# PEER query projection moved to split reduced-precision products, with the scratch buffers of the routing and selected-expert paths relocated

A Trainium2 kernel in raw Bass, reviewed for correctness before it was run.

## The reference

~~~python
import math
import jax, jax.numpy as jnp
from jax import lax
import numpy as np
D_MODEL = 1024
BATCH = 1
SEQ = 512
DEPTH = 1
HEAD_DIM = 64
ATTN_HEADS = 8
ATTN_KV_HEADS = 2
ATTN_WIDTH = ATTN_HEADS * HEAD_DIM
KV_WIDTH = ATTN_KV_HEADS * HEAD_DIM
WINDOW = 128
BLOCK = 128
RWKV_HEADS = 8
RWKV_WIDTH = RWKV_HEADS * HEAD_DIM
MIX_WIDTH = ATTN_WIDTH + RWKV_WIDTH
DECAY_LORA = 64
ICLR_LORA = 64
GATE_LORA = 128
ATTN_COLS = ATTN_WIDTH + 2 * KV_WIDTH
RWKV_COLS = 3 * RWKV_WIDTH + DECAY_LORA + ICLR_LORA + GATE_LORA
IN_COLS = ATTN_COLS + RWKV_COLS
PEER_HEADS = 8
PEER_NKEYS = 128
PEER_EXPERTS = PEER_NKEYS * PEER_NKEYS
PEER_QDIM = 256
PEER_HALF = PEER_QDIM // 2
PEER_TOPK = 16
PEER_CHUNK = 128
LN_EPS = 1e-5
GN_EPS = 64e-5
kernel_name = 'hymba_swa_sink_rwkv7_peer_deepnorm_adaln'
def _layer_norm(x, g, b):
    xf = x.astype(jnp.float32)
    mu = jnp.mean(xf, axis=-1, keepdims=True)
    var = jnp.mean(jnp.square(xf - mu), axis=-1, keepdims=True)
    return ((xf - mu) * lax.rsqrt(var + LN_EPS)).astype(x.dtype) * g + b
def _sliding_window_sink_attention(q, k, v, sink):
    B, S, H, Dh = q.shape
    KV = k.shape[2]
    G = H // KV
    NB = S // BLOCK
    qb = q.reshape(B, NB, BLOCK, KV, G, Dh)
    kb = k.reshape(B, NB, BLOCK, KV, Dh)
    vb = v.reshape(B, NB, BLOCK, KV, Dh)
    prev = lambda t: jnp.concatenate([jnp.zeros_like(t[:, :1]), t[:, :-1]], axis=1)
    kw = jnp.concatenate([prev(kb), kb], axis=2)
    vw = jnp.concatenate([prev(vb), vb], axis=2)
    s = jnp.einsum('bnqkgd,bnjkd->bnkgqj', qb, kw).astype(jnp.float32) * (Dh ** -0.5)
    qpos = jnp.arange(BLOCK)[:, None] + BLOCK
    kpos = jnp.arange(2 * BLOCK)[None, :]
    dist = qpos - kpos
    allowed = (dist >= 0) & (dist < WINDOW)
    valid = (jnp.arange(NB)[:, None] * BLOCK - BLOCK + kpos) >= 0
    mask = allowed[None, :, :] & valid[:, None, :]
    s = jnp.where(mask[None, :, None, None, :, :], s, -jnp.inf)
    sink_l = sink.astype(jnp.float32).reshape(KV, G)[None, None, :, :, None, None]
    m = jnp.maximum(jnp.max(s, axis=-1, keepdims=True), sink_l)
    p = jnp.exp(s - m)
    p = p / (jnp.sum(p, axis=-1, keepdims=True) + jnp.exp(sink_l - m))
    o = jnp.einsum('bnkgqj,bnjkd->bnqkgd', p.astype(v.dtype), vw)
    return o.reshape(B, S, H * Dh)
def _rwkv7_time_mix(p, mu, w0, w2, a0, a2, g2, k_k, k_a, r_k, lnx_g, lnx_b):
    B, S, _ = p.shape
    p_prev = jnp.pad(p, ((0, 0), (1, 0), (0, 0)))[:, :-1]
    p = p + (p_prev - p) * mu
    o0 = RWKV_WIDTH
    r = p[..., 0:o0]
    k = p[..., o0:2 * o0]
    v = p[..., 2 * o0:3 * o0]
    wd = p[..., 3 * o0:3 * o0 + DECAY_LORA]
    ad = p[..., 3 * o0 + DECAY_LORA:3 * o0 + DECAY_LORA + ICLR_LORA]
    gd = p[..., 3 * o0 + DECAY_LORA + ICLR_LORA:]
    w_log = -jax.nn.softplus(-(w0 + jnp.tanh(wd) @ w2)) - 0.5
    decay = jnp.exp(-jnp.exp(w_log.astype(jnp.float32)))
    a = jax.nn.sigmoid(a0 + ad @ a2)
    g = jax.nn.sigmoid(gd) @ g2
    hs = lambda t: t.reshape(B, S, RWKV_HEADS, HEAD_DIM)
    r, k, v, a, decay = hs(r), hs(k), hs(v), hs(a), hs(decay)
    kk = hs(k.reshape(B, S, RWKV_WIDTH) * k_k).astype(jnp.float32)
    kk = kk * lax.rsqrt(jnp.maximum(jnp.sum(kk * kk, axis=-1, keepdims=True), 1e-24))
    k = k * (1.0 + (a - 1.0) * hs(jnp.broadcast_to(k_a, (B, S, RWKV_WIDTH))))
    f32 = jnp.float32
    tm = lambda t: jnp.moveaxis(t.astype(f32), 1, 0)
    xs = (tm(r), tm(decay), tm(k), tm(v), tm(-kk), tm(kk * a.astype(f32)))
    def step(state, inp):
        r_t, w_t, k_t, v_t, na_t, b_t = inp
        sa = jnp.einsum('bhvk,bhk->bhv', state, na_t)
        state = state * w_t[:, :, None, :] + sa[..., None] * b_t[:, :, None, :] + v_t[..., None] * k_t[:, :, None, :]
        return state, jnp.einsum('bhvk,bhk->bhv', state, r_t)
    state0 = jnp.zeros((B, RWKV_HEADS, HEAD_DIM, HEAD_DIM), f32)
    _, ys = lax.scan(step, state0, xs)
    y = jnp.moveaxis(ys, 0, 1)
    mean = jnp.mean(y, axis=-1, keepdims=True)
    var = jnp.mean(jnp.square(y - mean), axis=-1, keepdims=True)
    y = ((y - mean) * lax.rsqrt(var + GN_EPS)).reshape(B, S, RWKV_WIDTH).astype(p.dtype) * lnx_g + lnx_b
    bonus = jnp.sum(r * k * r_k, axis=-1, keepdims=True) * v
    return (y + bonus.reshape(B, S, RWKV_WIDTH)) * g
def _peer(h, wq, subkeys, U, V):
    B, S, D = h.shape
    T = B * S
    hf = h.reshape(T, D)
    q = (hf @ wq).reshape(T, PEER_HEADS, 2, PEER_HALF)
    s = jnp.einsum('thcd,hcnd->thcn', q, subkeys).astype(jnp.float32)
    sv, si = lax.top_k(s, PEER_TOPK)
    cand = sv[:, :, 0, :, None] + sv[:, :, 1, None, :]
    cidx = si[:, :, 0, :, None] * PEER_NKEYS + si[:, :, 1, None, :]
    fv, fpos = lax.top_k(cand.reshape(T, PEER_HEADS, PEER_TOPK * PEER_TOPK), PEER_TOPK)
    fidx = jnp.take_along_axis(cidx.reshape(T, PEER_HEADS, PEER_TOPK * PEER_TOPK), fpos, axis=-1)
    gates = jax.nn.softmax(fv, axis=-1).astype(h.dtype)
    def chunk(args):
        xc, ic, gc = args
        u = jnp.take(U, ic, axis=0)
        act = jax.nn.gelu(jnp.einsum('chkd,cd->chk', u, xc), approximate=False)
        vv = jnp.take(V, ic, axis=0)
        return jnp.einsum('chk,chkd->cd', gc * act, vv)
    nc = T // PEER_CHUNK
    y = lax.map(chunk, (hf.reshape(nc, PEER_CHUNK, D),
                        fidx.reshape(nc, PEER_CHUNK, PEER_HEADS, PEER_TOPK),
                        gates.reshape(nc, PEER_CHUNK, PEER_HEADS, PEER_TOPK)))
    return y.reshape(B, S, D)
def setup_inputs(seed: int = 0) -> dict:
    key = jax.random.key(seed)
    ks = jax.random.split(key, 32)
    L, D = DEPTH, D_MODEL
    beta = (8.0 * DEPTH) ** -0.25
    nrm = lambda i, shape, sc: jax.random.normal(ks[i], shape, jnp.float32) * sc
    uni = lambda i, shape, lo, hi: jax.random.uniform(ks[i], shape, jnp.float32, lo, hi)
    return {
        'x': nrm(0, (BATCH, SEQ, D), 1.0),
        'c': nrm(1, (BATCH, D), 1.0),
        'ada_w': nrm(2, (L, D, 6 * D), 0.5 * D ** -0.5),
        'ada_b': nrm(3, (L, 6 * D), 0.02),
        'w_in': nrm(4, (L, D, IN_COLS), D ** -0.5),
        'attn_sink': nrm(5, (L, ATTN_HEADS), 1.0),
        'shift_mu': uni(6, (L, RWKV_COLS), 0.0, 1.0),
        'decay_w0': uni(7, (L, RWKV_WIDTH), -6.0, 1.0),
        'decay_w2': nrm(8, (L, DECAY_LORA, RWKV_WIDTH), 0.5 * DECAY_LORA ** -0.5),
        'iclr_a0': nrm(9, (L, RWKV_WIDTH), 0.5),
        'iclr_a2': nrm(10, (L, ICLR_LORA, RWKV_WIDTH), 0.5 * ICLR_LORA ** -0.5),
        'gate_g2': nrm(11, (L, GATE_LORA, RWKV_WIDTH), GATE_LORA ** -0.5),
        'k_k': 0.85 + nrm(12, (L, RWKV_WIDTH), 0.05),
        'k_a': 1.0 + nrm(13, (L, RWKV_WIDTH), 0.05),
        'r_k': nrm(14, (L, RWKV_HEADS, HEAD_DIM), 0.1),
        'lnx_g': 1.0 + nrm(15, (L, RWKV_WIDTH), 0.05),
        'lnx_b': nrm(16, (L, RWKV_WIDTH), 0.02),
        'w_out': nrm(17, (L, MIX_WIDTH, D), beta * MIX_WIDTH ** -0.5),
        'ln1_g': 1.0 + nrm(18, (L, D), 0.05),
        'ln1_b': nrm(19, (L, D), 0.02),
        'peer_wq': nrm(20, (L, D, PEER_HEADS * PEER_QDIM), D ** -0.5),
        'peer_subkeys': nrm(21, (L, PEER_HEADS, 2, PEER_NKEYS, PEER_HALF), PEER_HALF ** -0.5),
        'peer_u': nrm(22, (L, PEER_EXPERTS, D), D ** -0.5),
        'peer_v': nrm(23, (L, PEER_EXPERTS, D), beta),
        'ln2_g': 1.0 + nrm(24, (L, D), 0.05),
        'ln2_b': nrm(25, (L, D), 0.02),
    }
def reference(x, c, ada_w, ada_b, w_in, attn_sink, shift_mu, decay_w0, decay_w2, iclr_a0, iclr_a2,
              gate_g2, k_k, k_a, r_k, lnx_g, lnx_b, w_out, ln1_g, ln1_b, peer_wq, peer_subkeys,
              peer_u, peer_v, ln2_g, ln2_b):
    B, S, D = x.shape
    alpha = (2.0 * DEPTH) ** 0.25
    cs = jax.nn.silu(c)
    for l in range(DEPTH):
        mod = cs @ ada_w[l] + ada_b[l]
        sh1, sc1, gt1, sh2, sc2, gt2 = [m[:, None, :] for m in jnp.split(mod, 6, axis=-1)]
        h = x * (1.0 + sc1) + sh1
        proj = h @ w_in[l]
        q = proj[..., :ATTN_WIDTH].reshape(B, S, ATTN_HEADS, HEAD_DIM)
        k = proj[..., ATTN_WIDTH:ATTN_WIDTH + KV_WIDTH].reshape(B, S, ATTN_KV_HEADS, HEAD_DIM)
        v = proj[..., ATTN_WIDTH + KV_WIDTH:ATTN_COLS].reshape(B, S, ATTN_KV_HEADS, HEAD_DIM)
        y_attn = _sliding_window_sink_attention(q, k, v, attn_sink[l])
        y_rwkv = _rwkv7_time_mix(proj[..., ATTN_COLS:], shift_mu[l], decay_w0[l], decay_w2[l], iclr_a0[l],
                                 iclr_a2[l], gate_g2[l], k_k[l], k_a[l], r_k[l], lnx_g[l], lnx_b[l])
        y = jnp.concatenate([y_attn, y_rwkv], axis=-1) @ w_out[l]
        x = _layer_norm(alpha * x + gt1 * y, ln1_g[l], ln1_b[l])
        h = x * (1.0 + sc2) + sh2
        y = _peer(h, peer_wq[l], peer_subkeys[l], peer_u[l], peer_v[l])
        x = _layer_norm(alpha * x + gt2 * y, ln2_g[l], ln2_b[l])
    return x
_drawn_inputs = setup_inputs
def setup_inputs(seed=0):
    import zlib
    import numpy as np
    out = dict(_drawn_inputs(seed))
    spreads = {}
    factors = {'ada_b': 3.45,
     'attn_sink': 21.866,
     'decay_w2': 8.0,
     'iclr_a0': 3.979,
     'iclr_a2': 3.739,
     'k_k': 31.046,
     'k_a': 7.782,
     'r_k': 2.736,
     'lnx_g': 8.0,
     'lnx_b': 41.765,
     'ln2_b': 2.812}
    for name, (base, spread) in spreads.items():
        noise = np.random.default_rng([zlib.crc32(name.encode()), seed]).standard_normal(out[name].shape)
        drawn = base * np.exp(spread * noise) if base else spread * noise
        out[name] = __import__('jax').numpy.asarray(drawn.astype(out[name].dtype))
    for name, factor in factors.items():
        out[name] = (out[name] * factor).astype(out[name].dtype)
    return out
~~~

## The kernel before

This version passed the check below.

Parts that the change does not touch are left out, as marked.

~~~python
import concourse.bass as bass
from concourse import mybir
from contextlib import ExitStack
import math
D = 1024
T = 512
P = 128
KD = D // P
NT = T // P
HD = 64
HEADS = 8
PAIRS = HEADS // 2
ATTN_COLS = 768
RW_TILES = 14
CH = 64
NKEYS = 128
TOPK = 16
START = 8
LV = 6
GROUPS = NKEYS // 4
TD = T - P
BLOCKS = 16
TB = TD // BLOCKS
STEPS = TB // 4
ROUTED = 8
SETTLED = 2
SPREAD = ROUTED + SETTLED
LN_EPS = 1e-5
GN_EPS = 64e-5
ALPHA = 2.0 ** 0.25
KAPPA = math.exp(-0.5)
NEG = -1.0e30
# ... lines 33 to 35 left out
ALU = mybir.AluOpType
ACT = mybir.ActivationFunctionType
AX = mybir.AxisListType
R_C, R_ADAB, R_MU, R_W0, R_A0, R_KK, R_KA, R_RK, R_LXG, R_LXB = 0, 8, 56, 70, 74, 78, 82, 86, 90, 94
N_ROWS = 98
# ... lines 41 to 60 left out
def hybrid_layer(nc, x, c, ada_w, ada_b, w_in, attn_sink, shift_mu, decay_w0, decay_w2, iclr_a0, iclr_a2,
# ... lines 62 to 64 left out
    with ctx:
        held, phase = [], [1]
        starters = (nc.sync, nc.scalar, nc.vector, nc.gpsimd, nc.tensor)
        def sem(name):
            held.append(nc.alloc_semaphore(f"{name}_{phase[0]}"))
            starters[len(held) % len(starters)].sem_inc(held[-1], START)
            return held[-1]
        def bare(name):
            held.append(nc.alloc_semaphore(f"{name}_{phase[0]}"))
# ... lines 74 to 79 left out
        def keep(name, shape, dt=F32):
            return ctx.enter_context(nc.sbuf_tensor(name, shape, dt))
        bank = ctx.enter_context(nc.psum_tensor("bank", [P, 8 * 512], F32))
        banks = [bank[:, 512 * i:512 * i + 512] for i in range(8)]
        ident = keep("ident", [P, P])
        par = keep("par", [P, N_ROWS])
        mod = keep("mod", [P, 32])
        gt2 = keep("gt2", [P, D])
        wide = keep("wide", [P, KD, T])
        gt1 = keep("gt1", [P, D])
        x1_kept = nc.dram_tensor("x1_kept", [NT, P, D], F32, kind="Internal").ap()
        gates = nc.dram_tensor("gates", [P, GROUPS, BLOCKS, 4 * TB], F32, kind="Internal").ap()
        scored = nc.dram_tensor("scored", [NKEYS, P, TD], F32, kind="Internal").ap()
        mix = ExitStack()
        mix.__enter__()
        def mk(name, shape, dt=F32):
            return mix.enter_context(nc.sbuf_tensor(name, shape, dt))
# ... lines 97 to 100 left out
        PM = mk("PM", [P, RW_TILES, T])
        yT = wide
        SW = yT[:, 0:4, :]
        CS = yT[:, 4:8, :]
        AI = mk("AI", [P, PAIRS, T])
        GG = mk("GG", [P, PAIRS, T])
        KN = mk("KN", [P, PAIRS, T])
        BO = mk("BO", [P, PAIRS, T])
        PL = mk("PL", [P, PAIRS, T // CH])
        masks = mk("masks", [P, 2, P])
        lvl = mk("lvl", [P, LV, P])
        window = mk("window", [P, 2, 2 * P])
        mean2 = mk("mean2", [P, P])
        sinks = mk("sinks", [P, HEADS])
        emit_projections(nc, banks, sem, locals())
        fresh()
        emit_mixing(nc, banks, sem, locals())
        fresh()
        mix.close()
        hh = keep("hh", [P, KD, TD], F32R)
        hl = keep("hl", [P, KD, TD], F32R)
        urows = [keep(f"urows{s}", [P, D]) for s in range(4)]
        uraw = keep("uraw", [P, KD, P])
        uh = [keep(f"uh{s}", [P, KD, P], F32R) for s in range(2)]
        ul = [keep(f"ul{s}", [P, KD, P], F32R) for s in range(2)]
        act_out = keep("act_out", [P, 4, TD])
        htok = keep("htok", [P, D])
        usel = [keep(f"usel{k}", [P, D]) for k in range(3)] + [uraw[:, :, :].rearrange("p k e -> p (k e)")]
        vsel = [keep(f"vsel{k}", [P, D]) for k in range(4)]
        picks = keep("picks", [P, HEADS * TOPK], U32)
        shares = keep("shares", [P, HEADS * TOPK])
        dots, gel, wsel = (keep(n, [P, 4]) for n in ("dots", "gel", "wsel"))
        h2 = wide
        asked = ExitStack()
        wq = [asked.enter_context(nc.sbuf_tensor(f"wq{c}", [P, KD, P], F32)) for c in range(2)]
        sk = [asked.enter_context(nc.sbuf_tensor(f"sk{c}", [P, P], F32)) for c in range(2)]
        emit_mix_out(nc, banks, sem, locals())
        fresh()
        acc = wide[:, :, :].rearrange("p (t h) d -> p t (h d)", t=NT)
        emit_experts(nc, bank, banks, sem, locals())
def emit_projections(nc, banks, sem, v):
    (x, c, ada_w, ada_b, w_in, shift_mu, decay_w0, decay_w2, iclr_a0, iclr_a2, gate_g2, k_k, k_a, r_k, lnx_g,
     lnx_b) = (v[n] for n in ("x", "c", "ada_w", "ada_b", "w_in", "shift_mu", "decay_w0", "decay_w2", "iclr_a0",
                              "iclr_a2", "gate_g2", "k_k", "k_a", "r_k", "lnx_g", "lnx_b"))
    (ident, par, mod, gt1, gt2, diag2, qT, kT, vtok, PM, SW, CS, AI, GG, KN, BO, PL, masks, lvl, window, mean2,
# ... lines 146 to 149 left out
    with ctx:
        def sb(name, shape, dt=F32):
            return ctx.enter_context(nc.sbuf_tensor(name, shape, dt))
# ... lines 153 to 162 left out
        PD = sb("PD", [P, PAIRS, T])
# ... lines 164 to 252 left out
        def _(pool):
# ... lines 254 to 292 left out
            for p in range(PAIRS):
                pool.wait_ge(cs_scan, START + p + 1)
                pool.tensor_tensor(SW[:, p, :], CS[:, p, :], SW[:, p, :], ALU.subtract).then_inc(csm_up, 1)
            for p in range(PAIRS):
                pool.wait_ge(kp_up, START + p + 1)
# ... lines 298 to 606 left out
def emit_mixing(nc, banks, sem, v):
# ... lines 608 to 611 left out
    with ctx:
        def sb(name, shape, dt=F32):
            return ctx.enter_context(nc.sbuf_tensor(name, shape, dt))
        AR = sb("AR", [P, 2, 4, P])
        Bs, Ks, Vs = (sb(n, [P, 4, P]) for n in ("Bs", "Ks", "Vs"))
        BHs, KHs = (sb(n, [P, 4, P]) for n in ("BHs", "KHs"))
        RH = sb("RH", [P, 2, HEADS, HD])
        vwin = RH[:, 0, 0:4, :].rearrange("p (k a) d -> p k (a d)", k=2)
        VT = sb("VT", [P, HEADS * HD])
        BH, KH = (sb(n, [P, 2, 4, P]) for n in ("BH", "KH"))
        BM, KM = (sb(n, [P, HEADS, 2, P]) for n in ("BM", "KM"))
        PT = sb("PT", [P, HEADS, 2, P])
        NL = [[PT[:, 4 * g + 2 * b:4 * g + 2 * b + 2, :, :].rearrange("p a b c -> p (a b) c") for b in range(2)]
              for g in range(2)]
        DD, DT, XX = ([sb(f"{n}{g}", [P, 4, P]) for g in range(2)] for n in ("DD", "DT", "XX"))
        WW = sb("WW", [P, 2, HEADS, HD])
        QT = sb("QT", [P, 4, P])
        GT, HS = (sb(n, [P, 2, 4, P]) for n in ("GT", "HS"))
        dPL = sb("dPL", [P, 2, 4, P])
        S = [sb(f"S{c}", [P, 4, P]) for c in range(2)]
# ... lines 632 to 634 left out
        SC = KM[:, :, :, :].rearrange("p h u k -> p h (u k)")
        mx, nm, es, rs = (sb(n, [P, HEADS]) for n in ("mx", "nm", "es", "rs"))
        ON = sb("ON", [P, HEADS * HD])
# ... lines 638 to 901 left out
        def _(dve):
# ... lines 903 to 908 left out
            with dve.Fori(0, NT) as n:
                now, before = waits(dve, n)
                chain.enter(n, per)
                step = stepper(dve, chain)
                def mask(bank, dst, name, g, e):
                    dve.tensor_tensor(dst[:, 4 * g + e:4 * g + e + 3:2, :, :].rearrange("p h u t -> p h (u t)"),
                                      banks[bank][:, :].rearrange("p (h u) -> p h u", h=2),
# ... lines 916 to 960 left out
                now("m")
                dve.tensor_tensor(Yc[:, :, :], Y[:, :, :], four(banks[5][:, :]), ALU.subtract)\
                    .then_inc(ev["mc"], 1)
                now("va")
# ... lines 965 to 976 left out
                dve.tensor_scalar(nm[:, :], mx[:, :], -1.0, None, ALU.mult)
                dve.tensor_tensor(es[:, :], sinks[:, :], mx[:, :], ALU.subtract).then_inc(ev["mx"], 1)
                now("root")
                lx = [par[:, r:r + 4].unsqueeze(2).broadcast_to([P, 4, P]) for r in (R_LXG, R_LXB)]
# ... lines 981 to 1000 left out
class Norm:
# ... lines 1002 to 1014 left out
    def centred(self, dve, t, tile, gain):
        return dve.scalar_tensor_tensor(out=tile, in0=tile, scalar=self.mv[t % 2][:, 0:1], in1=gain,
                                        op0=ALU.subtract, op1=ALU.mult)
    def scaled(self, dve, step, t, tile, shift):
        step(dve.reciprocal(self.sd[t % 2][:, :], self.sd[t % 2][:, :]))
# ... lines 1020 to 1027 left out
def emit_mix_out(nc, banks, sem, v):
    (x, w_out, ln1_g, ln1_b, ident, mod, gt1, yT, x1_kept, h2, hh, hl, peer_wq, peer_subkeys, peer_u, wq, sk,
     urows) = (v[n] for n in ("x", "w_out", "ln1_g", "ln1_b", "ident", "mod", "gt1", "yT", "x1_kept", "h2", "hh",
                              "hl", "peer_wq", "peer_subkeys", "peer_u", "wq", "sk", "urows"))
    ctx = ExitStack()
    with ctx:
        def sb(name, shape, dt=F32):
            return ctx.enter_context(nc.sbuf_tensor(name, shape, dt))
# ... lines 1036 to 1049 left out
        def _(sp):
# ... lines 1051 to 1056 left out
            for c in range(2):
                sp.dma_start(wq[c][:, :, :], query_weights(peer_wq)[:, :, c * P:(c + 1) * P]).then_inc(asked_in, 16)
                sp.dma_start(sk[c][:, :], subkey_rows(peer_subkeys)[:, c, :]).then_inc(asked_in, 16)
            for s in range(4):
# ... lines 1061 to 1068 left out
        def _(pe):
# ... lines 1070 to 1091 left out
            turn(NT - 1)
        def split(dve, t):
            cols = slice(t * P, (t + 1) * P)
            dve.wait_ge(h_up, START + 8 * (t + 1))
            dve.tensor_copy(hh[:, :, cols], h2[:, :, cols]).then_inc(hh_up, 1)
            dve.wait_ge(hh_up, START + t + 1)
            dve.tensor_tensor(hl[:, :, cols], h2[:, :, cols], hh[:, :, cols].bitcast(F32), ALU.subtract)\
                .then_inc(hl_up, 1)
        @block.vector
        def _(dve):
# ... lines 1102 to 1111 left out
                                              op0=ALU.mult, op1=ALU.add))
                norm.moments(dve, step, t, x1[:, t, :]).then_inc(var_up, 1)
            def tail(t):
                dve.wait_ge(ln_in, START + 32)
                step(norm.centred(dve, t, x1[:, t, :], lg[:, :]))
                dve.wait_ge(root_up, START + t + 1)
                norm.scaled(dve, step, t, x1[:, t, :], lb[:, :]).then_inc(x1_up, 1)
            for t in range(NT):
                head(t)
                tail(t)
                if t >= 1:
                    split(dve, t - 1)
        @block.scalar
        def _(act):
            for t in range(NT):
                act.wait_ge(var_up, START + t + 1)
                norm.root(act, t).then_inc(root_up, 1)
                for k in range(KD):
                    act.wait_ge(xt_up, START + 2 * t + k // 4 + 1)
                    act.activation(h2[:, k, t * P:(t + 1) * P],
                                   banks[4 + 2 * (t % 2) + k // 4][:, (k % 4) * P:(k % 4 + 1) * P], ACT.Identity,
                                   bias=mod[:, 16 + k:17 + k], scale=mod[:, 24 + k:25 + k]).then_inc(h_up, 1)
class ExpertScores:
    def __init__(self, sem, banks, ident, hh, hl, peer_u, urows, uraw, uh, ul, act_out, scored):
        self.banks, self.ident, self.hh, self.hl = banks, ident, hh, hl
        self.u, self.uraw, self.uh, self.ul, self.out, self.scored = urows, uraw, uh, ul, act_out, scored
        self.u_in = [sem(f"u_in{s}") for s in range(4)]
        self.a_sent = [sem(f"a_sent{s}") for s in range(4)]
# ... lines 1140 to 1158 left out
    def product(self, pe, i, s, late, part=None):
        bank, uh, ul = self.banks[s % 2][:, 0:TD], self.uh[s % 2], self.ul[s % 2]
        if part in (None, 0):
            pe.wait_ge(self.uh_up, START + 8 * i + 2 * s + 2)
            pe.wait_ge(self.gelu_up, START + 4 * i + (s - 1))
        steps = [x for k in range(KD) for x in ((uh, k, self.hh), (uh, k, self.hl))]
        steps += [(ul, k, self.hh) for k in range(KD)]
        for n in range(3 * KD) if part is None else range(12 * part, 12 * part + 12):
            if n == 2 * KD:
                if late:
                    pe.wait_ge(self.bank_out, START + 8 * i + 2 * s + 2)
                    pe.wait_ge(self.ul_up, START + 4 * SPREAD + 1)
                else:
                    pe.wait_ge(self.ul_up, START + 4 * i + s + 1)
            u, k, h = steps[n]
            last = pe.matmul(bank, u[:, k, :], h[:, k, :], start=(n == 0), stop=(n == 3 * KD - 1))
        if part in (None, 1):
            last.then_inc(self.a_up, 1)
    def evacuate(self, act, i, s, late):
        act.wait_ge(self.a_up, START + 4 * i + (s - 1))
        for h in range(2):
            act.wait_ge(self.turned, START + 8 * i + 2 * s + h + 1)
            act.activation(self.uh[s % 2][:, 4 * h:4 * h + 4, :],
                           self.banks[2 + h][:, :].rearrange("p (k e) -> p k e", k=4), ACT.Copy)\
                .then_inc(self.uh_up, 1)
            if late:
                continue
            if h == 0:
                act.wait_ge(self.ul_up, START + 4 * i + s)
            act.activation(self.uraw[:, 4 * h:4 * h + 4, :],
                           self.banks[2 + h][:, :].rearrange("p (k e) -> p k e", k=4), ACT.Copy)\
                .then_inc(self.bank_out, 1)
    def remainder(self, pool, i, s):
        pool.wait_ge(self.bank_out, START + 8 * i + 2 * s + 2)
        pool.wait_ge(self.uh_up, START + 8 * i + 2 * s + 2)
        pool.wait_ge(self.a_up, START + 4 * i + (s - 1))
        pool.tensor_tensor(self.ul[s % 2][:, :, :], self.uraw[:, :, :], self.uh[s % 2][:, :, :].bitcast(F32),
                           ALU.subtract).then_inc(self.ul_up, 1)
    def late_remainder(self, dve, i, s):
        dve.wait_ge(self.a_up, START + 4 * i + (s - 1))
        for h in range(2):
            dve.wait_ge(self.uh_up, START + 8 * i + 2 * s + h + 1)
            dve.tensor_tensor(self.ul[s % 2][:, 4 * h:4 * h + 4, :],
                              self.banks[2 + h][:, :].rearrange("p (k e) -> p k e", k=4),
                              self.uh[s % 2][:, 4 * h:4 * h + 4, :].bitcast(F32), ALU.subtract)\
                .then_inc(self.bank_out, 1)
    def gelu(self, act, i, s):
        act.wait_ge(self.a_up, START + 4 * i + s + 1)
        act.wait_ge(self.a_sent[s], START + 16 * i)
        act.activation(self.out[:, s, :], self.banks[s % 2][:, 0:TD], ACT.Gelu).then_inc(self.gelu_up, 1)
PICKED = HEADS * TOPK
class Picked:
    def __init__(self, nc, sem, bare, peer_u, peer_v, htok, usel, vsel, picks, shares, dots, gel, wsel, ysel):
        self.nc, self.rows = nc, (peer_u[0], peer_v[0])
        self.htok, self.usel, self.vsel, self.picks, self.shares = htok, usel, vsel, picks, shares
        self.dots, self.gel, self.wsel, self.y = dots, gel, wsel, ysel
        self.us_in = [bare(f"us_in{k}") for k in range(4)]
# ... lines 1216 to 1221 left out
    def dot(self, dve, k, n):
        dve.wait_ge(self.us_in[k], 16 * n + 16)
        dve.scalar_tensor_tensor(out=self.usel[k][:, :], in0=self.usel[k][:, :], scalar=1.0, in1=self.htok[:, :],
                                 op0=ALU.mult, op1=ALU.mult, accum_out=self.dots[:, k % 4:k % 4 + 1])\
            .then_inc(self.dot_up, 1)
# ... lines 1227 to 1248 left out
def emit_experts(nc, bank, banks, sem, v):
    (htok, usel, vsel, picks, shares, dots, gel, wsel, ysel) = (
        v[n] for n in ("htok", "usel", "vsel", "picks", "shares", "dots", "gel", "wsel", "gt1"))
    (peer_wq, peer_subkeys, peer_u, peer_v, ln2_g, ln2_b, ident, h2, hh, hl, gates, scored, x1_kept, gt2, out, acc,
     wq, sk, urows, uraw, uh, ul, act_out) = (
        v[n] for n in ("peer_wq", "peer_subkeys", "peer_u", "peer_v", "ln2_g", "ln2_b", "ident", "h2", "hh", "hl",
                       "gates", "scored", "x1_kept", "gt2", "out", "acc", "wq", "sk", "urows", "uraw", "uh", "ul",
                       "act_out"))
    ctx, routing = ExitStack(), ExitStack()
    with ctx:
        def rt(name, shape, dt=F32):
            return routing.enter_context(nc.sbuf_tensor(name, shape, dt))
        FV, IS, JS = (rt(n, [P, NT, HEADS, TOPK]) for n in ("FV", "IS", "JS"))
        skT = [rt(f"skT{c}", [P, P]) for c in range(2)]
        q2 = [rt(f"q2{c}", [P, T]) for c in range(2)]
        SS = rt("SS", [P, 8, 8, NKEYS])
        last3 = rt("last3", [P, 8, NKEYS])
        st2 = rt("st2", [P, 8, NKEYS])
        cands = [SS[:, k].rearrange("p (t a) (c b) -> p t (a c) b", t=NT, b=TOPK) for k in range(2)]
        cand2 = st2[:, :, :].rearrange("p (t a) (c b) -> p t (a c) b", t=NT, b=TOPK)
        sv = rt("sv", [P, 8, TOPK])
        si = rt("si", [P, 8, TOPK], U32)
        sif = rt("sif", [P, 8, TOPK])
        fv = rt("fv", [P, NT, TOPK])
        fp = rt("fp", [P, NT, TOPK], U32)
        fa = [rt(f"fa{c}", [P, NT * TOPK], U32) for c in range(2)]
        ff = [rt(f"ff{c}", [P, NT * TOPK]) for c in range(2)]
        iota = rt("iota", [P, P])
        iota16 = iota[:, 0:TOPK]
        gatepost = rt("gatepost", [P, 1])
        tot = rt("tot", [P, NT, HEADS])
        routing.close()
        v["asked"].close()
        def sb(name, shape, dt=F32):
            return ctx.enter_context(nc.sbuf_tensor(name, shape, dt))
        vraw = [sb(f"vraw{s}", [P, D]) for s in range(4)]
        vh = [sb(f"vh{s}", [P, D], F32R) for s in range(4)]
        vl = [sb(f"vl{s}", [P, D], F32R) for s in range(4)]
        act_in = sb("act_in", [P, 4, TD])
        gt = [sb(f"gtile{q}", [P, BLOCKS, 4, TB]) for q in range(2)]
        w = [sb(f"w{b}", [P, TD]) for b in range(2)]
        wh = [sb(f"wh{s}", [P, TD], F32R) for s in range(4)]
        wl = [sb(f"wl{s}", [P, TD], F32R) for s in range(4)]
        norm = Norm(nc, sb, "n2_")
        x1s = urows
        lg, lb = (m.rearrange(r)[:, 0:D] for m, r in ((gt[0][:, :, :, :], "p b j t -> p (b j t)"),
                                                      (act_out[:, :, :], "p s t -> p (s t)")))
        SLOTS = 3
        turned = [m.rearrange("p u n -> p (u n)") for m in (last3[:, 0:3, :], last3[:, 4:7, :], st2[:, 0:3, :])]
        OI, OJ = ([h2[:, SLOTS * j + q, :].rearrange("p (t n) -> p t n", t=4) for q in range(SLOTS)]
                  for j in range(2))
        stage = [SS[:, 4 * b:4 * b + 3, :, :].rearrange("p h t n -> p (h t n)")
                 .rearrange("p (j t) -> p j t", t=TB) for b in range(2)]
        scores = ExpertScores(sem, banks, ident, hh, hl, peer_u, urows, uraw, uh, ul, act_out, scored)
        sel = Picked(nc, sem, v["bare"], peer_u, peer_v, htok, usel, vsel, picks, shares, dots, gel, wsel, ysel)
        ht_up, ht_out, picks_up = sem("ht_up"), sem("ht_out"), sem("picks_up")
        wq_in = [sem(f"wq_in{c}") for c in range(2)]
        sk_in = [sem(f"sk_in{c}") for c in range(2)]
        q_up, q_out, k_up, k_out, s_up, s_out = (sem(n) for n in ("q_up", "q_out", "k_up", "k_out", "s_up", "s_out"))
        iota_up, picked, p_dve, p_soft = (sem(n) for n in ("iota_up", "picked", "p_dve4", "p_soft"))
        less_up, exp_up, gate_up, t_up, t_out = (
            sem(n) for n in ("less_up", "exp_up4", "gate_up4", "t_up4", "t_out4"))
        hot, spread, staged = sem("hot"), sem("spread"), sem("staged")
        sent = [sem(f"sent{b}") for b in range(2)]
        v_in = [sem(f"v_in{s}") for s in range(4)]
        ai_in = [sem(f"ai_in{s}") for s in range(4)]
        g_in = [sem(f"g_in{q}") for q in range(2)]
        w_up, wh_up, wl_up, vh_up, vl_up, v_used = (
            sem(n) for n in ("w_up", "wh_up", "wl_up", "vh_up", "vl_up", "v_used"))
        ln_in, y_up, var_up, root_up, x2_up, p_end = (
            sem(n) for n in ("ln_in6", "y_up6", "var_up6", "root_up6", "x2_up", "p_end"))
        x1_in, out_sent = [sem(f"x1_in{t}") for t in range(NT)], sem("out_sent")
        vsrc = expert_rows(peer_v)
        CLEAR = SPREAD + BLOCKS
        LAST = GROUPS - 1
        def steps_of(s):
            return ((0, 1), (2,), (3, 4), (5,))[s]
        ORDER = (3, 0, 1, 2)
        LATER = 3 * BLOCKS
        SECOND = LATER + 4 * (LAST - CLEAR)
        nc.all_engine_barrier()
        block = ctx.enter_context(nc.Block())
        @block.sync
        def _(sp):
            wv, kv = query_weights(peer_wq), subkey_rows(peer_subkeys)
            def experts(i, s):
                scores.load(sp, i, s)
                scores.store(sp, i, s - 1) if s else None
            with sp.Fori(0, ROUTED) as i:
                nxt = (i + 1) % HEADS
                for c in range(2):
                    sp.wait_ge(q_up, START + 2 * i + (c + 1))
                    sp.dma_start(wq[c][:, :, :], wv[:, :, bass.ds((2 * nxt + c) * P, P)]).then_inc(wq_in[c], 16)
                    sp.wait_ge(k_up, START + 2 * i + (c + 1))
                    sp.dma_start(sk[c][:, :], kv[:, bass.ds(2 * nxt + c, 1), :].rearrange("n o d -> n (o d)"))\
                        .then_inc(sk_in[c], 16)
                for s in range(4):
                    experts(i, s)
                scores.store(sp, i, 3)
            with sp.Fori(ROUTED, SPREAD) as i:
                for s in range(4):
                    experts(i, s)
                scores.store(sp, i, 3)
            with sp.Fori(0, BLOCKS // 2) as b:
                for o in range(2):
                    i = 2 * b + (SPREAD + o)
                    for s in range(4):
                        experts(i, s)
# ... lines 1357 to 1373 left out
            for c in range(2):
                sp.wait_ge(wq_in[c], START + 16 * HEADS)
                sp.wait_ge(sk_in[c], START + 16 * HEADS)
                sp.wait_ge(sent[c], START + 16 * (BLOCKS // 2))
# ... lines 1378 to 1405 left out
                following(2 * p + 2, 0, True)
            following(LAST - 2, 1, True)
            following(LAST - 1, 0, False)
            sp.dma_start(lg, ln2_g.rearrange("o n -> (o n)").partition_broadcast(P)).then_inc(ln_in, 16)
            for u, t in enumerate(ORDER):
                sp.wait_ge(x2_up, START + u + 1)
                sp.dma_start(out[0, t * P:(t + 1) * P, :], acc[:, t, :]).then_inc(out_sent, 16)
            sp.wait_ge(out_sent, START + 16 * NT)
        @block.gpsimd
        def _(pool):
            pool.iota(iota[:, :], pattern=[[1, P]], base=0, channel_multiplier=0,
                      allow_small_or_imprecise_dtypes=True).then_inc(iota_up, 1)
            with pool.Fori(0, SPREAD) as i:
                for s in range(4):
                    scores.remainder(pool, i, s)
            scores.remainder(pool, SPREAD, 0)
            def fetched(first, c, done, back):
                for k in range(c):
                    if done + k >= back:
                        pool.wait_ge(sel.dot_up, START + done + k - back + 1)
                    sel.fetch(pool, sel.usel[first + k], sel.rows[0], done + k, sel.us_in[first + k])
                for k in range(c):
                    if done + k >= back:
                        pool.wait_ge(sel.y_up, START + 1 + done + k - back + 1)
                    sel.fetch(pool, sel.vsel[first + k], sel.rows[1], done + k, sel.vs_in[first + k])
            pool.wait_ge(picks_up, START + 1)
            for i in range(BLOCKS):
                fetched(0, 3, 3 * i, 3)
            pool.wait_ge(scores.ul_up, START + 4 * SPREAD + 1)
            for i in range(LAST - CLEAR):
                fetched(0, 4, LATER + 4 * i, 3 if i == 0 else 4)
# ... lines 1437 to 1439 left out
        def _(pe):
            def following(i, s):
                if s < 3:
                    scores.turn(pe, i, s + 1)
                else:
                    scores.turn(pe, i + 1, 0)
            scores.turn(pe, 0, 0)
            for j in range(2):
                for k in range(4):
                    last = pe.transpose(banks[4 + j][:, k * P:(k + 1) * P], h2[:, 4 * j + k, TD:], ident[:, :])
                last.then_inc(ht_up, 1)
            pe.wait_ge(ht_out, START + 2)
            with pe.Fori(0, ROUTED) as i:
                for c in range(2):
                    pe.wait_ge(wq_in[c], START + 16 * i)
                    pe.wait_ge(q_out, START + 2 * i)
                    for k in range(KD):
                        last = pe.matmul(banks[4 + c][:, :], wq[c][:, k, :], h2[:, k, :], start=(k == 0),
                                         stop=(k == KD - 1))
                    last.then_inc(q_up, 1)
                    pe.wait_ge(sk_in[c], START + 16 * i)
                    pe.wait_ge(k_out, START + 2 * i + c)
                    pe.transpose(banks[6][:, c * P:(c + 1) * P], sk[c][:, :], ident[:, :]).then_inc(k_up, 1)
                following(i, 0)
                for c in range(2):
                    pe.wait_ge(q_out, START + 2 * i + (c + 1))
                    pe.wait_ge(k_out, START + 2 * i + (c + 1))
                    pe.wait_ge(s_out, START + 2 * i + c)
                    for t in range(NT):
                        last = pe.matmul(banks[7][:, t * P:(t + 1) * P], q2[c][:, t * P:(t + 1) * P],
                                         skT[c][:, :], start=True, stop=True)
                    last.then_inc(s_up, 1)
                    if c == 0:
                        scores.product(pe, i, 0, False)
                for s in range(1, 4):
                    following(i, s)
                    scores.product(pe, i, s, False)
            with pe.Fori(ROUTED, SPREAD) as i:
                for s in range(4):
                    following(i, s)
                    scores.product(pe, i, s, False)
            for j, src in enumerate((IS, JS, FV)):
                pe.wait_ge(less_up, START + 1)
                if j == 2:
# ... lines 1484 to 1488 left out
            pe.wait_ge(t_out, START + 3)
            with pe.Fori(SPREAD, CLEAR) as i:
                for s in range(4):
                    following(i, s)
                    for j, q in enumerate(steps_of(s)):
                        if len(steps_of(s)) == 2:
                            scores.product(pe, i, s, True, j)
                        else:
                            scores.product(pe, i, s, True)
                        n = STEPS * (i - SPREAD) + q
                        pe.wait_ge(hot, START + n + 1)
                        pe.wait_ge(staged, START + n - 2)
                        for k in range(4):
                            last = pe.matmul(banks[4 + q % SLOTS][:, k * P:(k + 1) * P], OI[q % SLOTS][:, k, :],
                                             OJ[q % SLOTS][:, k, :], start=True, stop=True)
                        last.then_inc(spread, 1)
            with pe.Fori(CLEAR, LAST) as i:
# ... lines 1506 to 1547 left out
                last.then_inc(y_up, 1)
        @block.scalar
        def _(act):
            def following(i, s, late):
                if s < 3:
                    scores.evacuate(act, i, s + 1, late)
                else:
                    scores.evacuate(act, i + 1, 0, late)
            scores.evacuate(act, 0, 0, False)
            for j in range(2):
                act.wait_ge(ht_up, START + j + 1)
                act.activation(htok[:, 512 * j:512 * j + 512], banks[4 + j][:, :], ACT.Copy).then_inc(ht_out, 1)
            with act.Fori(0, ROUTED) as i:
                for c in range(2):
                    act.wait_ge(q_up, START + 2 * i + (c + 1))
                    act.wait_ge(s_up, START + 2 * i)
                    act.activation(q2[c][:, :], banks[4 + c][:, :], ACT.Copy).then_inc(q_out, 1)
                    act.wait_ge(k_up, START + 2 * i + (c + 1))
                    act.activation(skT[c][:, :], banks[6][:, c * P:(c + 1) * P], ACT.Copy).then_inc(k_out, 1)
                following(i, 0, False)
                for c in range(2):
                    act.wait_ge(s_up, START + 2 * i + (c + 1))
                    act.wait_ge(picked, START + i - 1)
                    act.activation(SS[:, bass.ds(i % 2, 1), 4 * c:4 * c + 4, :].rearrange("p o t n -> p (o t n)"),
                                   banks[7][:, :], ACT.Copy).then_inc(s_out, 1)
                    if c == 0:
                        scores.gelu(act, i, 0)
                for s in range(1, 4):
                    following(i, s, False)
                    scores.gelu(act, i, s)
            with act.Fori(ROUTED, SPREAD) as i:
                for s in range(4):
                    following(i, s, False)
                    scores.gelu(act, i, s)
            act.wait_ge(less_up, START + 1)
            act.activation(FV[:, :, :, :], FV[:, :, :, :], ACT.Exp).then_inc(exp_up, 1)
            for j in range(3):
                act.wait_ge(t_up, START + j + 1)
                act.activation(turned[j][:, :], banks[4 + j][:, 0:TD], ACT.Copy).then_inc(t_out, 1)
            with act.Fori(0, BLOCKS // 2) as b:
                for o in range(2):
                    i = 2 * b + (SPREAD + o)
                    act.wait_ge(sent[o], START + 16 * b)
                    for s in range(4):
                        following(i, s, True)
                        if s == 2:
                            sel.gelus(act, 0, 3, 3 * (i - SPREAD))
                        for q in steps_of(s):
                            act.wait_ge(spread, START + 2 * STEPS * b + (STEPS * o + q + 1))
                            act.activation(stage[o][:, :, 4 * q:4 * q + 4],
                                           banks[4 + q % SLOTS][:, :].rearrange("p (t j) -> p j t", t=4), ACT.Copy)\
                                .then_inc(staged, 1)
                        scores.gelu(act, i, s)
# ... lines 1601 to 1632 left out
        def _(dve):
# ... lines 1634 to 1636 left out
            with dve.Fori(0, HEADS // 2) as g:
# ... lines 1638 to 1657 left out
                for k in range(2):
                    h, st, cand = 2 * g + k, SS[:, k], cands[k]
                    dve.wait_ge(s_out, START + 2 * h + 2)
                    dve.tensor_copy(gatepost[:, :], iota16[:, 0:1])
                    best16([st[:, u, :] for u in range(8)], [st2[:, u, :] for u in range(8)], sv, si, 8)
                    dve.tensor_copy(sif[:, :, :], si[:, :, :])
                    settled(dve.tensor_tensor(cand[:, :, :, :], sv[:, 0:4, :].unsqueeze(3).broadcast_to([P, NT, TOPK, TOPK]),
# ... lines 1665 to 1686 left out
            flat = tot[:, :, :].rearrange("p t h -> p (t h)")
            dve.tensor_tensor(top, top, flat.unsqueeze(2).broadcast_to([P, heads, TOPK]), ALU.subtract)\
                .then_inc(less_up, 1)
            dve.scalar_tensor_tensor(out=picks[:, :], in0=IS[:, NT - 1, :, :].rearrange("p h k -> p (h k)"),
# ... lines 1691 to 1701 left out
            def hot_step(i, q):
                n = STEPS * (i - SPREAD) + q
                dve.wait_ge(spread, START + n - 2)
                dve.tensor_tensor(OI[q % SLOTS], iota[:, :].unsqueeze(1).broadcast_to([P, 4, P]),
                                  turned[0][:, bass.ds(4 * n, 4)].unsqueeze(2)
                                  .broadcast_to([P, 4, P]), ALU.is_equal)
                for k in range(4):
                    at = bass.ds(4 * n + k, 1)
                    last = dve.tensor_scalar(OJ[q % SLOTS][:, k, :], iota[:, :], turned[1][:, at], turned[2][:, at],
                                             ALU.is_equal, ALU.mult)
                last.then_inc(hot, 1)
            def following(i, s):
                if s < 3:
                    scores.late_remainder(dve, i, s + 1)
                else:
                    scores.late_remainder(dve, i + 1, 0)
            with dve.Fori(SPREAD, CLEAR) as i:
                t = i - SPREAD
                for s in range(4):
                    for q in steps_of(s):
# ... lines 1722 to 1757 left out
            def remainders(g, s):
                dve.wait_ge(v_used, START + 4 * g + (s - 3))
                dve.wait_ge(vh_up, START + 4 * g + (s + 1))
                dve.tensor_tensor(vl[s][:, :], vraw[s][:, :], vh[s][:, :].bitcast(F32), ALU.subtract)\
                    .then_inc(vl_up, 1)
                dve.wait_ge(wh_up, START + 4 * g + (s + 1))
                dve.tensor_tensor(wl[s][:, :], w[s % 2][:, :], wh[s][:, :].bitcast(F32), ALU.subtract)\
                    .then_inc(wl_up, 1)
            def group(g, q, turn_of_gates, pair):
# ... lines 1767 to 1812 left out
_INS = ["x", "c", "ada_w", "ada_b", "w_in", "attn_sink", "shift_mu", "decay_w0", "decay_w2", "iclr_a0", "iclr_a2",
        "gate_g2", "k_k", "k_a", "r_k", "lnx_g", "lnx_b", "w_out", "ln1_g", "ln1_b", "peer_wq", "peer_subkeys",
        "peer_u", "peer_v", "ln2_g", "ln2_b"]
def kernel(**inputs):
# ... lines 1817 to 1821 left out
    for name in _INS:
        a = np.ascontiguousarray(inputs[name])
        arrays["in_" + name] = a
        args.append(nc.dram_tensor("in_" + name, a.shape, mybir.dt.from_np(a.dtype), kind="ExternalInput").ap())
    args.append(nc.dram_tensor("out_x", (1, T, D), F32, kind="ExternalOutput").ap())
# ... lines 1827 to 1830 left out
~~~

## The change

The query projection of the PEER layer stops using full fp32 matmuls and takes three F32R products instead: rounded weights times rounded activations, rounded weights times the activation remainder, and the weight remainder times rounded activations. `hh` and `hl` grow to all 512 tokens so the query path can share them with the expert scores. ScalarE rounds each head's weights into `wqh` and GpSimd computes the remainders `wql`, both one head ahead and interleaved with the expert work. Since `h2` is no longer read by the query matmuls, the gathered U rows move into it, and the one-hot tiles `OI` and `OJ` move into idle parts of `SS`, `st2` and `q2`.

~~~diff
--- before.py
+++ after.py
@@ -116,22 +116,23 @@
         fresh()
         emit_mixing(nc, banks, sem, locals())
         fresh()
         mix.close()
-        hh = keep("hh", [P, KD, TD], F32R)
-        hl = keep("hl", [P, KD, TD], F32R)
+        hh = keep("hh", [P, KD, T], F32R)
+        hl = keep("hl", [P, KD, T], F32R)
         urows = [keep(f"urows{s}", [P, D]) for s in range(4)]
         uraw = keep("uraw", [P, KD, P])
         uh = [keep(f"uh{s}", [P, KD, P], F32R) for s in range(2)]
         ul = [keep(f"ul{s}", [P, KD, P], F32R) for s in range(2)]
         act_out = keep("act_out", [P, 4, TD])
         htok = keep("htok", [P, D])
-        usel = [keep(f"usel{k}", [P, D]) for k in range(3)] + [uraw[:, :, :].rearrange("p k e -> p (k e)")]
+        h2 = wide
+        halves = [h2[:, 2 * k:2 * k + 2, :].rearrange("p k t -> p (k t)") for k in range(3)]
+        usel = halves + [uraw[:, :, :].rearrange("p k e -> p (k e)")]
         vsel = [keep(f"vsel{k}", [P, D]) for k in range(4)]
         picks = keep("picks", [P, HEADS * TOPK], U32)
         shares = keep("shares", [P, HEADS * TOPK])
         dots, gel, wsel = (keep(n, [P, 4]) for n in ("dots", "gel", "wsel"))
-        h2 = wide
         asked = ExitStack()
         wq = [asked.enter_context(nc.sbuf_tensor(f"wq{c}", [P, KD, P], F32)) for c in range(2)]
         sk = [asked.enter_context(nc.sbuf_tensor(f"sk{c}", [P, P], F32)) for c in range(2)]
         emit_mix_out(nc, banks, sem, locals())
@@ -1120,8 +1121,9 @@
                 head(t)
                 tail(t)
                 if t >= 1:
                     split(dve, t - 1)
+            split(dve, NT - 1)
         @block.scalar
         def _(act):
             for t in range(NT):
                 act.wait_ge(var_up, START + t + 1)
@@ -1170,9 +1172,9 @@
                     pe.wait_ge(self.ul_up, START + 4 * SPREAD + 1)
                 else:
                     pe.wait_ge(self.ul_up, START + 4 * i + s + 1)
             u, k, h = steps[n]
-            last = pe.matmul(bank, u[:, k, :], h[:, k, :], start=(n == 0), stop=(n == 3 * KD - 1))
+            last = pe.matmul(bank, u[:, k, :], h[:, k, 0:TD], start=(n == 0), stop=(n == 3 * KD - 1))
         if part in (None, 1):
             last.then_inc(self.a_up, 1)
     def evacuate(self, act, i, s, late):
         act.wait_ge(self.a_up, START + 4 * i + (s - 1))
@@ -1272,8 +1274,9 @@
         fv = rt("fv", [P, NT, TOPK])
         fp = rt("fp", [P, NT, TOPK], U32)
         fa = [rt(f"fa{c}", [P, NT * TOPK], U32) for c in range(2)]
         ff = [rt(f"ff{c}", [P, NT * TOPK]) for c in range(2)]
+        wqh, wql = ([rt(f"{n}{c}", [P, KD, P], F32R) for c in range(2)] for n in ("wqh", "wql"))
         iota = rt("iota", [P, P])
         iota16 = iota[:, 0:TOPK]
         gatepost = rt("gatepost", [P, 1])
         tot = rt("tot", [P, NT, HEADS])
@@ -1294,17 +1297,18 @@
         lg, lb = (m.rearrange(r)[:, 0:D] for m, r in ((gt[0][:, :, :, :], "p b j t -> p (b j t)"),
                                                       (act_out[:, :, :], "p s t -> p (s t)")))
         SLOTS = 3
         turned = [m.rearrange("p u n -> p (u n)") for m in (last3[:, 0:3, :], last3[:, 4:7, :], st2[:, 0:3, :])]
-        OI, OJ = ([h2[:, SLOTS * j + q, :].rearrange("p (t n) -> p t n", t=4) for q in range(SLOTS)]
-                  for j in range(2))
+        OI = [SS[:, 3, 0:4, :], SS[:, 3, 4:8, :], st2[:, 4:8, :]]
+        OJ = [SS[:, 7, 0:4, :], SS[:, 7, 4:8, :], q2[0][:, :].rearrange("p (t n) -> p t n", t=4)]
         stage = [SS[:, 4 * b:4 * b + 3, :, :].rearrange("p h t n -> p (h t n)")
                  .rearrange("p (j t) -> p j t", t=TB) for b in range(2)]
         scores = ExpertScores(sem, banks, ident, hh, hl, peer_u, urows, uraw, uh, ul, act_out, scored)
         sel = Picked(nc, sem, v["bare"], peer_u, peer_v, htok, usel, vsel, picks, shares, dots, gel, wsel, ysel)
         ht_up, ht_out, picks_up = sem("ht_up"), sem("ht_out"), sem("picks_up")
         wq_in = [sem(f"wq_in{c}") for c in range(2)]
         sk_in = [sem(f"sk_in{c}") for c in range(2)]
+        wqh_up, wql_up = ([sem(f"{n}{c}") for c in range(2)] for n in ("wqh_up", "wql_up"))
         q_up, q_out, k_up, k_out, s_up, s_out = (sem(n) for n in ("q_up", "q_out", "k_up", "k_out", "s_up", "s_out"))
         iota_up, picked, p_dve, p_soft = (sem(n) for n in ("iota_up", "picked", "p_dve4", "p_soft"))
         less_up, exp_up, gate_up, t_up, t_out = (
             sem(n) for n in ("less_up", "exp_up4", "gate_up4", "t_up4", "t_out4"))
@@ -1336,9 +1340,9 @@
                 scores.store(sp, i, s - 1) if s else None
             with sp.Fori(0, ROUTED) as i:
                 nxt = (i + 1) % HEADS
                 for c in range(2):
-                    sp.wait_ge(q_up, START + 2 * i + (c + 1))
+                    sp.wait_ge(wql_up[c], START + i + 1)
                     sp.dma_start(wq[c][:, :, :], wv[:, :, bass.ds((2 * nxt + c) * P, P)]).then_inc(wq_in[c], 16)
                     sp.wait_ge(k_up, START + 2 * i + (c + 1))
                     sp.dma_start(sk[c][:, :], kv[:, bass.ds(2 * nxt + c, 1), :].rearrange("n o d -> n (o d)"))\
                         .then_inc(sk_in[c], 16)
@@ -1414,9 +1418,21 @@
         @block.gpsimd
         def _(pool):
             pool.iota(iota[:, :], pattern=[[1, P]], base=0, channel_multiplier=0,
                       allow_small_or_imprecise_dtypes=True).then_inc(iota_up, 1)
-            with pool.Fori(0, SPREAD) as i:
+            def query_rest(i, c):
+                pool.wait_ge(wqh_up[c], START + i + 1)
+                pool.wait_ge(q_up, START + 2 * i + (c - 1))
+                pool.tensor_tensor(wql[c][:, :, :], wq[c][:, :, :], wqh[c][:, :, :].bitcast(F32), ALU.subtract)\
+                    .then_inc(wql_up[c], 1)
+            for c in range(2):
+                query_rest(0, c)
+            with pool.Fori(0, ROUTED - 1) as i:
+                for s in range(4):
+                    scores.remainder(pool, i, s)
+                    if s in (1, 2):
+                        query_rest(i + 1, s - 1)
+            with pool.Fori(ROUTED - 1, SPREAD) as i:
                 for s in range(4):
                     scores.remainder(pool, i, s)
             scores.remainder(pool, SPREAD, 0)
             def fetched(first, c, done, back):
@@ -1450,13 +1466,17 @@
                 last.then_inc(ht_up, 1)
             pe.wait_ge(ht_out, START + 2)
             with pe.Fori(0, ROUTED) as i:
                 for c in range(2):
-                    pe.wait_ge(wq_in[c], START + 16 * i)
+                    pe.wait_ge(wqh_up[c], START + i + 1)
                     pe.wait_ge(q_out, START + 2 * i)
-                    for k in range(KD):
-                        last = pe.matmul(banks[4 + c][:, :], wq[c][:, k, :], h2[:, k, :], start=(k == 0),
-                                         stop=(k == KD - 1))
+                    steps = [(wqh[c], hh, k) for k in range(KD)] + [(wqh[c], hl, k) for k in range(KD)]
+                    steps += [(wql[c], hh, k) for k in range(KD)]
+                    for n, (m, h, k) in enumerate(steps):
+                        if n == 2 * KD:
+                            pe.wait_ge(wql_up[c], START + i + 1)
+                        last = pe.matmul(banks[4 + c][:, :], m[:, k, :], h[:, k, :], start=(n == 0),
+                                         stop=(n == 3 * KD - 1))
                     last.then_inc(q_up, 1)
                     pe.wait_ge(sk_in[c], START + 16 * i)
                     pe.wait_ge(k_out, START + 2 * i + c)
                     pe.transpose(banks[6][:, c * P:(c + 1) * P], sk[c][:, :], ident[:, :]).then_inc(k_up, 1)
@@ -1556,8 +1576,14 @@
             scores.evacuate(act, 0, 0, False)
             for j in range(2):
                 act.wait_ge(ht_up, START + j + 1)
                 act.activation(htok[:, 512 * j:512 * j + 512], banks[4 + j][:, :], ACT.Copy).then_inc(ht_out, 1)
+            def query_round(i, c):
+                act.wait_ge(wq_in[c], START + 16 * i)
+                act.wait_ge(q_up, START + 2 * i + (c - 1))
+                act.activation(wqh[c][:, :, :], wq[c][:, :, :], ACT.Copy).then_inc(wqh_up[c], 1)
+            for c in range(2):
+                query_round(0, c)
             with act.Fori(0, ROUTED) as i:
                 for c in range(2):
                     act.wait_ge(q_up, START + 2 * i + (c + 1))
                     act.wait_ge(s_up, START + 2 * i)
@@ -1574,8 +1600,10 @@
                         scores.gelu(act, i, 0)
                 for s in range(1, 4):
                     following(i, s, False)
                     scores.gelu(act, i, s)
+                    if s > 1:
+                        query_round(i + 1, s - 2)
             with act.Fori(ROUTED, SPREAD) as i:
                 for s in range(4):
                     following(i, s, False)
                     scores.gelu(act, i, s)
~~~

## The check

The check is the build for the chip, then a run in the instruction-level simulator with its race detector on. The run must end, and the outputs must be finite and agree with the reference within bounds. The ways it can end:

A. it passes
B. a data race: two accesses to the same memory (SBUF, PSUM or DRAM) that nothing orders, a PSUM bank conflict among them
C. a semaphore race: a wait that different increments can meet, or an increment or clear that is not ordered with a wait and can change what the wait sees
D. deadlock or hang: instructions wait on each other for ever, whether the build finds the cycle, the simulator stops, or the run times out
E. NaN or inf turns up in an output or on the way
F. wrong values: finite, but they differ from the reference by more than the check allows
G. a read of memory that was never written or still holds another tile's data, or an access out of bounds
H. the build refuses the kernel: no space, an operand or instruction that the hardware rules do not allow, or a check of the builder such as low-precision accumulation
I. the chip stops the program with an error

## The review, before the run

**Interleaving of the new work on GpSimd and ScalarE (least trusted).** Both engines run in program order, so each new wait must be met without anything queued behind it.

- GpSimd, trip i: `remainder(i,0)`, `remainder(i,1)`, `query_rest(i+1,0)`, `remainder(i,2)`, `query_rest(i+1,1)`, `remainder(i,3)`. This follows from `if s in (1, 2): query_rest(i + 1, s - 1)`.
- ScalarE, trip i: `evacuate(i,2)`, `gelu(i,1)`, `evacuate(i,3)`, `gelu(i,2)`, `query_round(i+1,0)`, `evacuate(i+1,0)`, `gelu(i,3)`, `query_round(i+1,1)`. This follows from `if s > 1: query_round(i + 1, s - 2)`.

Trip 0, counting above START:
- `query_round(0,c)` and `query_rest(0,c)` pass, so each `wqh_up[c]` and `wql_up[c]` is 1.
- `remainder(0,0)` and `remainder(0,1)` bring `ul_up` to 2.
- GpSimd then enters `query_rest(1,0)` and waits for `wqh_up[0]` ≥ 2. Only `query_round(1,0)` can supply that.
- ScalarE passes `evacuate(0,2)`, which needs `ul_up` ≥ 2, and `gelu(0,1)`.
- In `evacuate(0,3)`, `act.wait_ge(self.ul_up, START + 4 * i + s)` needs `ul_up` ≥ 3. Only `remainder(0,2)` supplies it, and that sits behind the blocked `query_rest(1,0)`.
- Without that wait the cycle remains. `gelu(0,2)` needs `a_up` = 3, and `product(0,2)` needs `ul_up` ≥ 3 at `n == 2 * KD`.

ScalarE therefore waits on GpSimd and GpSimd on ScalarE. `ul_up` has no other source: `late_remainder` increments `bank_out`, and the total of `4 * SPREAD + 1` awaited elsewhere matches one increment per `remainder`. The second channel has the same fault: `query_rest(i+1,1)` precedes `remainder(i,3)`, while `query_round(i+1,1)` follows `gelu(i,3)`. Issuing the remainders after s = 2 and s = 3 would break both cycles.

**`wq`, `wqh`, `wql` hazards, order aside.** Safe.
- SP reloads `wq[c]` after `wql_up[c]` ≥ i+1, which implies both readers of `wq[c]` have finished.
- ScalarE overwrites `wqh[c]` after `q_up` reaches 2i+c+1. PE had already waited for `wql_up[c]`, so GpSimd's read is done too.
- GpSimd overwrites `wql[c]` under the same `q_up` count.
- `wql_up[c]` totals 8, and SP needs at most 8. `wqh_up[c]` totals 9 because of the wrapped head; the ninth is unused.

**Space.** The kept tensors come to about 122,900 bytes per partition, `asked` to 9,216 and routing, with 16,384 new bytes, to about 72,300. The sum is about 204,500. The Trainium skill's SBUF page gives about 208 KiB usable, 212,992 bytes, so it fits. The later phase needs about 206,000 and is 4 KiB smaller than before.

**Aliases.**
- `usel[0..2]` cover `h2[:, 0:6]`. The remaining PE reads of `h2` are the `htok` transposes, ordered before the gathers through `ht_up`, ScalarE, `s_out`, DVE and `picks_up`.
- These also overlap `acc[0..2]`. The writer of `acc` is not shown; it is presumably the final normalisation, after the last dot.
- `OI`/`OJ` use `SS[:,3]`, `SS[:,7]`, `st2[:,4:8]` and `q2[0]`. `stage` uses `SS[:,0:3]` and `SS[:,4:7]`, and `turned` uses `st2[:,0:3]`, so they are disjoint.
- PE's reads of `q2[0]` end before `s_up`, which DVE sees through `s_out`. Slot reuse keeps `spread` ≥ n-2.
- The later phase overlays `wqh`/`wql` only after SP's final `sent` wait, which follows the last ScalarE and PE uses.

**`hh`/`hl` columns.** `split(dve, NT - 1)` fills columns 384:512 before the phase barrier. Expert products still read `h[:, k, 0:TD]`, so their bank shape is unchanged.

**Matmul rules.** Both operands are F32R, 512 fp32 columns fill one bank, and `start`/`stop` bracket 24 products in `banks[4 + c]`, guarded by `q_out`.

**Numerics.** Dropping remainder times remainder is the scheme the expert scores already use. A near-tie in the top-k is the only concern, and the run would have to get that far.

Chances: A 2, B 1, C 0.5, D 94, E 0.3, F 1, G 0.4, H 0.6, I 0.2.

Forecast: D

## The result

The version deadlocked.

~~~text
DeadlockException: Deadlock detected!
simulate(): machine quiescent with 31 timeline(s) still parked — deadlock:
  core 0 I-5166: parked on DeviceAcquire { device: Engine { engine: PE, component: WAIT_STAGE }, role: OTHER, parts: DeviceParts { mask: 65535, mode: 0 } }
  core 0 I-5166: parked on SemWait { wait: SyncWait { sync_type: semaphore, id: 111, ant_name: Some("ul_up_4"), wait_mode: sem_ge_reg, wait_value: None, wait_reg: Some("PE_tmp_5163") }, receive_overhead_ns: 29 }
  core 0 I-5167: parked on DeviceAcquire { device: Engine { engine: PE, component: WAIT_STAGE }, role: OTHER, parts: DeviceParts { mask: 65535, mode: 0 } }
  core 0 I-5168: parked on DeviceAcquire { device: Engine { engine: PE, component: WAIT_STAGE }, role: OTHER, parts: DeviceParts { mask: 65535, mode: 0 } }
  core 0 I-5169: parked on DeviceAcquire { device: Engine { engine: PE, component: WAIT_STAGE }, role: OTHER, parts: DeviceParts { mask: 65535, mode: 0 } }
  core 0 I-5170: parked on DeviceAcquire { device: Engine { engine: PE, component: WAIT_STAGE }, role: OTHER, parts: DeviceParts { mask: 65535, mode: 0 } }
  core 0 I-5171: parked on DeviceAcquire { device: Engine { engine: PE, component: WAIT_STAGE }, role: OTHER, parts: DeviceParts { mask: 65535, mode: 0 } }
  core 0 I-5172: parked on DeviceAcquire { device: Engine { engine: PE, component: WAIT_STAGE }, role: OTHER, parts: DeviceParts { mask: 65535, mode: 0 } }
  core 0 I-5173: parked on DeviceAcquire { device: Engine { engine: PE, component: WAIT_STAGE }, role: OTHER, parts: DeviceParts { mask: 65535, mode: 0 } }
  core 0 I-6535: parked on SemWait { wait: SyncWait { sync_type: semaphore, id: 111, ant_name: Some("ul_up_4"), wait_mode: sem_ge_reg, wait_value: None, wait_reg: Some("Activation_tmp_6532") }, receive_overhead_ns: 8 }
  core 0 I-6537: parked on DeviceAcquire { device: Engine { engine: Activation, component: WAIT_STAGE }, role: OTHER, parts: DeviceParts { mask: 65535, mode: 0 } }
  core 0 I-7351: parked on SemWait { wait: SyncWait { sync_type: semaphore, id: 142, ant_name: Some("s_out_4"), wait_mode: sem_ge_reg, wait_value: None, wait_reg: Some("DVE_tmp_7348") }, receive_overhead_ns: 7 }
  core 0 I-7352: parked on DeviceAcquire { device: Engine { engine: DVE, component: WAIT_STAGE }, role: OTHER, parts: DeviceParts { mask: 65535, mode: 0 } }
  core 0 I-7353: parked on DeviceAcquire { device: Engine { engine: DVE, component: WAIT_STAGE }, role: OTHER, parts: DeviceParts { mask: 65535, mode: 0 } }
[cut]
~~~

## The repair

A later version passed the same check. Against the failing version:

~~~diff
--- before.py
+++ after.py
@@ -1593,22 +1593,22 @@
                 following(i, 0, False)
                 for c in range(2):
                     act.wait_ge(s_up, START + 2 * i + (c + 1))
                     act.wait_ge(picked, START + i - 1)
                     act.activation(SS[:, bass.ds(i % 2, 1), 4 * c:4 * c + 4, :].rearrange("p o t n -> p (o t n)"),
                                    banks[7][:, :], ACT.Copy).then_inc(s_out, 1)
                     if c == 0:
                         scores.gelu(act, i, 0)
                 for s in range(1, 4):
+                    if s < 3:
+                        query_round(i + 1, s - 1)
                     following(i, s, False)
                     scores.gelu(act, i, s)
-                    if s > 1:
-                        query_round(i + 1, s - 2)
             with act.Fori(ROUTED, SPREAD) as i:
                 for s in range(4):
                     following(i, s, False)
                     scores.gelu(act, i, s)
             act.wait_ge(less_up, START + 1)
             act.activation(FV[:, :, :, :], FV[:, :, :, :], ACT.Exp).then_inc(exp_up, 1)
             for j in range(3):
                 act.wait_ge(t_up, START + j + 1)
                 act.activation(turned[j][:, :], banks[4 + j][:, 0:TD], ACT.Copy).then_inc(t_out, 1)
~~~

## Why

**Code order.** From `evacuate(i,2)` on, ScalarE's order in trip i is `evacuate(i,2)`, `gelu(i,1)`, `evacuate(i,3)`, `gelu(i,2)`, `query_round(i+1,0)`, `evacuate(i+1,0)`, `gelu(i,3)`, `query_round(i+1,1)`. The `query_round` places come from `if s > 1:` with `query_round(i + 1, s - 2)` after `scores.gelu(act, i, s)`.

GpSimd's order is `remainder(i,0)`, `remainder(i,1)`, `query_rest(i+1,0)`, `remainder(i,2)`, `query_rest(i+1,1)`, `remainder(i,3)`. It comes from `if s in (1, 2):` with `query_rest(i + 1, s - 1)`.

**Arithmetic, trip 0, counts above START.**
- The calls before the loops bring `wqh_up[0]` to 1.
- `remainder(0,0)` and `remainder(0,1)` bring `ul_up` to 2.
- GpSimd enters `query_rest(1,0)`, where `pool.wait_ge(wqh_up[c], START + i + 1)` asks for 2. Only `query_round(1,0)` supplies it.
- ScalarE reaches `evacuate(0,3)` earlier in its own stream. `act.wait_ge(self.ul_up, START + 4 * i + s)` asks for 3. Only `remainder(0,2)` supplies it, and that call stands behind the blocked `query_rest(1,0)`.

Each engine holds, later in its own stream, what the other waits for. PE is caught too: `product(0,2)` asks for `ul_up` of 3 through `pe.wait_ge(self.ul_up, START + 4 * i + s + 1)`. DVE has had `s_out` of 2 for head 0 and needs 4 for head 1, which ScalarE's next trip would give.

The tool agrees. I-5166 on PE and I-6535 on Activation are both parked on `ul_up_4`, and I-7351 on DVE is parked on `s_out_4`.

Channel 1 carries the same fault. `query_rest(i+1,1)` stands before `remainder(i,3)`. `query_round(i+1,1)` stands after `evacuate(i+1,0)` and `gelu(i,3)`, and both need `ul_up` of 4i+4.

**The repair.** It deletes the call after `gelu` and puts `if s < 3:` with `query_round(i + 1, s - 1)` ahead of `following(i, s, False)`.
- `query_round(i+1,0)` now precedes `evacuate(i,2)`. `remainder(i,2)`, which stands behind `query_rest(i+1,0)`, is no longer needed before it.
- `query_round(i+1,1)` now precedes `evacuate(i,3)`. What comes before it needs at most `ul_up` of 4i+2, which `remainder(i,1)` gives before either `query_rest`.

Its other waits are `wq_in[c]` of 16(i+1) and `q_up` of 2i+c+1. They rest on the first part of trip i and on `wql_up[c]` of i+1, all supplied earlier as far as the printed lines show. No wait was removed or weakened; the new places of the calls break the cycle, and the passing run confirms it.

The widened `hh` and `hl`, the extra `split(dve, NT - 1)`, the new homes of `usel`, `OI` and `OJ`, and SP's switch to `wql_up[c]` play no part in this cycle. The repair leaves them all as they were.

**Not settled.** The waits hold their values in registers (`wait_value: None`), so the trip is a count from the code and not a reading. The printed part of the listing is cut before any GpSimd entry, so GpSimd's park on `wqh_up` is derived. No run is shown of the other cure, issuing `query_rest` after s = 2 and s = 3 on GpSimd.

## On a chip

Yes, the kernel would hang on a chip: the cycle is made of real semaphore waits in two instruction streams, and, apart from the `START` that `sem` adds, nothing else in the printed code increments `ul_up` or `wqh_up[c]`. The Trainium skill's page "Debugging Trainium Hangs" lists an unsatisfiable set of semaphore waits as a cause of kernel hangs, and its PSUM page says the ScalarE and GpSimd queues are strict FIFO. No chip run is shown.

## The review in hindsight

The review was right in both cause and letter. The deciding step was to write out the two program orders side by side and then put numbers on trip 0: `ul_up` at 2 when GpSimd stops, 3 asked by `evacuate(0,3)`, and the only supplier behind the stop.

It also closed two escapes. It argued from the printed code that `ul_up` has no other source, and showed that removing the ScalarE wait would not help, because `product(0,2)` needs the same count. The tool's PE entry on `ul_up_4` bears out that second point. Finding the same inversion on channel 1 mattered as well, since a cure for channel 0 alone would have moved the hang to `query_rest(i+1,1)`, in front of `remainder(i,3)`.

Its proposed cure moves the GpSimd calls later, while the shown repair moves the ScalarE calls earlier. The review said that its cure "would break both cycles", which holds for the two cycles it named. No run of that order is shown, and the body of `scores.load`, which bears on whether SP could join a new cycle, is among the lines left out.

## What to carry to other kernels

When a prefetch for the next trip is threaded into loops on two in-order engines, write both instruction orders side by side. For each new wait, check that its supplier does not stand behind a wait that needs something queued after the new wait. Count the first trip with real semaphore values, and check every channel, since a second one can hold the same inversion. A wait can have exactly the right threshold and still hang because of where the call is placed.
